# A change to a kernel

A Trainium2 kernel in Tile for eight cores. Each change is traced through the code before it is run; then its result is given, and at the end why.

## The inputs

From the reference program:

~~~python
D_MODEL = 1024
BATCH = 1
SEQ = 256
DEPTH = 2
CHUNK = 64
QBLK = 128
EPS = 1e-6
A_HEADS = 8
A_HEAD_DIM = 64
A_WIDTH = A_HEADS * A_HEAD_DIM
A_DECAY_LORA = 64
A_AAA_LORA = 64
A_GATE_LORA = 128
A_GN_EPS = 64e-5
A_DECAY_SCALE = 0.6065306597126334
A_SHIFT_COLS = 3 * A_WIDTH + A_DECAY_LORA + A_AAA_LORA + A_GATE_LORA
A_SPLIT_POINTS = (A_WIDTH, 2 * A_WIDTH, 3 * A_WIDTH, 3 * A_WIDTH + A_DECAY_LORA,
                  3 * A_WIDTH + A_DECAY_LORA + A_AAA_LORA)
B_HEADS = 8
B_HEAD_DIM = 64
B_WIDTH = B_HEADS * B_HEAD_DIM
C_HEADS = 4
C_QK_DIM = 64
C_V_DIM = 2 * C_QK_DIM
C_QK_COLS = C_HEADS * 2 * C_QK_DIM
C_WIDTH = C_HEADS * C_V_DIM
ROPE_THETA = 500000.0
C_ROT_DIMS = C_QK_DIM // 4
N_BRANCHES = 3
D_FF = 2816
CONV_WIDTH = 3
GROUP_POINTS = (A_SHIFT_COLS,
                A_SHIFT_COLS + 3 * B_WIDTH,
                A_SHIFT_COLS + 3 * B_WIDTH + 2 * C_QK_COLS + C_WIDTH)
IN_COLS = GROUP_POINTS[2] + N_BRANCHES * D_MODEL
def setup_float32(seed: int = 0) -> dict:
    key = jax.random.key(0)
    ks = iter(jax.random.split(key, 40))
    nrm = lambda shape, scale: scale * jax.random.normal(next(ks), shape, jnp.float32)
    L, D = DEPTH, D_MODEL
    return {
        'x': nrm((BATCH, SEQ, D), 1.0),
        'norm_mix_g': 1.0 + nrm((L, D), 0.02),
        'norm_ffn_g': 1.0 + nrm((L, D), 0.02),
        'w_in': nrm((L, D, IN_COLS), D ** -0.5),
        'rwkv_mu': jax.random.uniform(next(ks), (L, A_SHIFT_COLS), jnp.float32),
        'rwkv_w0': nrm((L, A_WIDTH), 0.5),
        'rwkv_w_up': nrm((L, A_DECAY_LORA, A_WIDTH), 0.5 * A_DECAY_LORA ** -0.5),
        'rwkv_a0': nrm((L, A_WIDTH), 0.5),
        'rwkv_a_up': nrm((L, A_AAA_LORA, A_WIDTH), 0.5 * A_AAA_LORA ** -0.5),
        'rwkv_g_up': nrm((L, A_GATE_LORA, A_WIDTH), A_GATE_LORA ** -0.5),
        'rwkv_k_k': 0.85 + nrm((L, A_WIDTH), 0.05),
        'rwkv_k_a': 1.0 + nrm((L, A_WIDTH), 0.05),
        'rwkv_r_k': nrm((L, A_HEADS, A_HEAD_DIM), 0.1),
        'rwkv_ln_w': 1.0 + nrm((L, A_WIDTH), 0.02),
        'rwkv_ln_b': nrm((L, A_WIDTH), 0.02),
        'diff_lambda': nrm((L, 4, C_QK_DIM), 0.1),
        'diff_subln_g': 1.0 + nrm((L, C_V_DIM), 0.02),
        'w_branch_a': nrm((L, A_WIDTH, D), A_WIDTH ** -0.5),
        'w_branch_b': nrm((L, B_WIDTH, D), B_WIDTH ** -0.5),
        'w_branch_c': nrm((L, C_WIDTH, D), C_WIDTH ** -0.5),
        'w_out': nrm((L, D, D), D ** -0.5),
        'ffn_w_up': nrm((L, D, 2 * D_FF), D ** -0.5),
        'ffn_conv_w': nrm((L, CONV_WIDTH, 2 * D_FF), CONV_WIDTH ** -0.5),
        'ffn_conv_b': nrm((L, 2 * D_FF), 0.02),
        'ffn_w_down': nrm((L, D_FF, D), D_FF ** -0.5),
        'norm_final_g': 1.0 + nrm((D,), 0.02),
    }
def setup_float32(seed=0):
    import zlib
    import numpy as np
    out = dict(_drawn_inputs(seed))
    spreads = {}
    factors = {'norm_ffn_g': 2.879,
     'rwkv_k_k': 8.0,
     'rwkv_ln_w': 7.148,
     'rwkv_ln_b': 6.401,
     'diff_lambda': 5.249,
     'diff_subln_g': 4.801,
     'ffn_conv_b': 2.954,
     'norm_final_g': 2.794}
    for name, (base, spread) in spreads.items():
        noise = np.random.default_rng([zlib.crc32(name.encode()), seed]).standard_normal(out[name].shape)
        drawn = base * np.exp(spread * noise) if base else spread * noise
        out[name] = __import__('jax').numpy.asarray(drawn.astype(out[name].dtype))
    for name, factor in factors.items():
        out[name] = (out[name] * factor).astype(out[name].dtype)
    return out
def setup_inputs():
    return {k: jnp.asarray(v).astype(jnp.bfloat16) for k, v in setup_float32(0).items()}
~~~

## The kernel

This version passes the check below. Parts that the changes do not touch are left out, as marked.

~~~python
from contextlib import ExitStack
import numpy as np
import ml_dtypes
import concourse.bass as bass
from concourse import mybir
F32 = mybir.dt.float32
BF = mybir.dt.bfloat16
ACTF = mybir.ActivationFunctionType
ALU = mybir.AluOpType
AX = mybir.AxisListType
ALL = ("core_a", "core_b", "hbm")
L = 2
DBG = False
KAP = 0.6065306597126334 / 2.0
NEG = -1.0e30
def input_shard_spec():
    s = {}
    for n in ("rwkv_w0", "rwkv_a0", "rwkv_k_k", "rwkv_k_a", "rwkv_ln_w", "rwkv_ln_b", "norm_ffn_g"):
        s[n] = (None, ALL)
    for n in ("rwkv_w_up", "rwkv_a_up", "rwkv_g_up", "w_branch_a", "w_branch_b", "w_branch_c", "w_out", "ffn_w_down"):
        s[n] = (None, None, ALL)
    s["rwkv_r_k"] = (None, ALL, None)
    s["norm_final_g"] = (ALL,)
    return s
def _consts():
    i = np.arange(128)
    eye = (i[:, None] == i[None, :]).astype(np.float32)
    ge = (i[:, None] >= i[None, :]).astype(np.float32)
    lt = (i[:, None] < i[None, :]).astype(np.float32)
    le = (i[:, None] <= i[None, :]).astype(np.float32)
# ... lines 31 to 56 left out
    per = []
# ... lines 58 to 63 left out
    per = np.stack(per).astype(ml_dtypes.bfloat16)
    return off, tab, per
def kernel(tc, ins, outs):
    nc = tc.nc
    with ExitStack() as es:
        sb = es.enter_context(tc.sbuf_pool(name="sb", bufs=1))
        pp = es.enter_context(tc.psum_pool(name="pp", bufs=1))
        _body(tc, nc, ins, outs[0], sb, pp, es)
def _body(tc, nc, ins, out, sb, pp, es):
    V, S, G, T, SP = nc.vector, nc.scalar, nc.gpsimd, nc.tensor, nc.sync
# ... lines 74 to 83 left out
    NB = {"nq": 4, "Ts": 2, "gt": 3, "e": 2, "sl": 2, "xsg": 2, "stp": 2, "dgr": 1,
          }
    def sbt(shape, dt, name):
        cnt[0] += 1
        nb = int(np.prod(shape[1:])) * (4 if dt == F32 else 2)
        if name in ("xt", "xg0", "xsc", "of"):
            return sb.tile(shape, dt, name=f"{name}_{cnt[0]}", tag="big", bufs=3)
        if inlayer[0]:
            return sb.tile(shape, dt, name=f"{name}_{cnt[0]}", tag=name, bufs=NB.get(name, 1))
        return sb.tile(shape, dt, name=f"{name}_{cnt[0]}")
    alt = {"pj": 0, "pa": 0, "px": 0, "pb": 0}
    def ps(tag, shape=None, dt=F32):
        cnt[0] += 1
        shape = shape or [128, 256]
        full = [128, 512] if dt == F32 else [128, 1024]
        if tag in alt:
            alt[tag] ^= 1
            tag = f"{tag}{alt[tag]}"
        t = pp.tile(full, dt, name=f"{tag}_{cnt[0]}", tag=tag, bufs=1)
        n = int(np.prod(shape[1:]))
        v = t[0:shape[0], 0:n]
        if len(shape) == 3:
            v = v.rearrange("p (a b) -> p a b", a=shape[1])
        return v
    def mm(o, l, r, start, stop, **kw):
        return T.matmul(o, lhsT=l, rhs=r, start=start, stop=stop, **kw)
    NT = tab_np.shape[1]
    eye = sbt([128, 128], BF, "eye")
# ... lines 112 to 114 left out
    per = sbt([128, 512], BF, "per")
    def C(n):
        o, w = off[n]
        return tab[:, o:o + w]
# ... lines 119 to 146 left out
    FT = [(0, 128), (128, 128), (256, 96)]
    hold = [None]
    def dma(out, in_):
        d = SP.dma_start(out=out, in_=in_)
        if hold[0] is not None:
            tc.add_manual_dep(d.ins, hold[0].ins.name, mybir.DependencyInfo(mybir.DependencyClass.Sync, mybir.DependencyReason.DATA),
                              reason="load in the gap between two exchanges")
            hold[0] = None
    def load_win(l, names):
        src = ins["w_in"][l]
        for n in names:
            c, wd, base, mul = groups[n]
            if mul is None:
                sl = src[:, base:base + wd]
            elif mul == "c":
                sl = src[:, bass.ds(chead * 128 + base, wd)]
            else:
                sl = src[:, bass.ds(pid * mul + base, wd)]
            dma(out=ws[l].win[:, :, c:c + wd], in_=sl.rearrange("(k p) c -> p k c", p=128))
    def load_br(l):
        w = ws[l]
        SP.dma_start(out=w.wc[:], in_=ins["w_branch_c"][l].rearrange("(h p) c -> p h c", p=128))
        for n, t in (("w_branch_b", w.wb), ("w_branch_a", w.wa)):
            for i in range(2):
                SP.dma_start(out=t[64 * i:64 * i + 64, :, :], in_=ins[n][l].rearrange("(h p) c -> p h c", p=64))
        SP.dma_start(out=w.wo[:], in_=ins["w_out"][l].rearrange("(h p) c -> p h c", p=128))
    def load_up(l, gs=(0, 1)):
        for g in gs:
            dma(out=ws[l].up[:, :, 352 * g:352 * g + 352],
                in_=ins["ffn_w_up"][l][:, bass.ds(pid * 352 + 2816 * g, 352)].rearrange("(k p) c -> p k c", p=128))
    def load_dn(l, ts=(0, 1, 2)):
        for t in ts:
            fo, fw = FT[t]
            dma(out=ws[l].dn[0:fw, t, :, :],
                in_=ins["ffn_w_down"][l].rearrange("(r q) c -> q r c", r=8)[fo:fo + fw])
# ... lines 182 to 188 left out
    lnw = sbt([128, L, 64], BF, "lnw")
    lnb = sbt([128, L, 64], BF, "lnb")
    dlam = sbt([128, L, 4, 64], BF, "dlam")
    MAN = {mybir.EngineType.SP, mybir.EngineType.PE, mybir.EngineType.DVE, mybir.EngineType.Activation, mybir.EngineType.Pool}
# ... lines 193 to 197 left out
    S.dma_start(out=prow[0:8, :], in_=ins["norm_mix_g"][0].rearrange("(k p) -> k p", p=128))
    for l in range(L):
        S.dma_start(out=prow[8 + 2 * l:10 + 2 * l, :], in_=ins["rwkv_mu"][l, 1536:1792].rearrange("(w c) -> w c", w=2))
    V.memset(wup[:], 0.0)
    G.dma_start(out=p64[:, 0:192].rearrange("l (g c) -> l g c", g=3),
                in_=ins["rwkv_mu"][:, 0:1536].rearrange("l (g c) -> l g c", g=3)[:, :, bass.ds(gpid * 64, 64)])
    for i, n in enumerate(("rwkv_a0", "rwkv_k_k", "rwkv_k_a")):
        G.dma_start(out=p64[:, 192 + 64 * i:256 + 64 * i], in_=ins[n][:, :])
    G.dma_start(out=p64[:, 384:448], in_=ins["rwkv_r_k"][:, 0, :])
    G.dma_start(out=aup[64:128, :, :], in_=ins["rwkv_a_up"][:, :, :].rearrange("l p c -> p l c"))
    G.dma_start(out=wup[0:64, :, :], in_=ins["rwkv_w_up"][:, :, :].rearrange("l p c -> p l c"))
    G.dma_start(out=wup[64:65, :, :], in_=ins["rwkv_w0"][:, :].rearrange("(o l) c -> o l c", o=1))
# ... lines 210 to 243 left out
    omt = sbt([128, 386], F32, "omt")
# ... lines 245 to 256 left out
    fst = sbt([128, 1], F32, "fst")
# ... lines 258 to 273 left out
    def bcast(n, src, l):
        dst = exs[n][:]
        s = cc.sems[semi[0]]
        semi[0] += 1
        inc = cc.remote_dma_broadcast_einops(dst, src, remote_sem=s, repeat="R p f -> S p R f")
        cc.wait_inc(s, inc, acquire=[dst])
        if DBG:
            d = nc.dram_tensor(f"dbg_ex{n}{l}", list(dst.shape), F32 if n[0] == "S" else BF)
            SP.dma_start(out=d[:], in_=dst)
        return exs[n]
    def tr_small(dst, src, n):
        T.transpose(dst, src, eye[0:n, 0:n])
    def warm(n, src, bank="pj"):
        p = ps(bank)
        for _ in range(n):
            mm(p, src[:, 0:128], src, True, True)
    dact = sbt([128, 2], F32, "dact")
    def preload(func, src):
        S.activation(out=dact[0:64, 0:1], in_=src[0:64], func=func)
    warm(18, padded["PB"][:])
# ... lines 294 to 302 left out
        S.activation(out=junk[:], in_=xt[:, tb, :], func=ACTF.Square, accum_out=ss0[:, tb:tb + 1])
# ... lines 304 to 307 left out
        V.tensor_scalar(out=xg0[:, k, :], in0=p, scalar1=pcol[:, k:k + 1], scalar2=None, op0=ALU.mult)
# ... lines 309 to 318 left out
    V.tensor_scalar(out=omu[:], in0=pcol[:, 14:18], scalar1=-1.0, scalar2=1.0, op0=ALU.mult, op1=ALU.add)
    okr = sbt([128, 4], F32, "okr")
    V.tensor_scalar(out=okr[:, 0:2], in0=p64c[:, 0:2], scalar1=-1.0, scalar2=1.0, op0=ALU.mult, op1=ALU.add)
    V.tensor_scalar(out=okr[0:64, 2:4], in0=p64c[0:64, 2:4], scalar1=-1.0, scalar2=1.0, op0=ALU.mult, op1=ALU.add)
    def mucol(l, i, j):
        if i in (0, 3):
            t, c = (pcol, 14) if j == 0 else (omu, 0)
            c += 2 * l + (i == 3)
        else:
            t, c = (p64c, 0) if j == 0 else (okr, 0)
            c += l + 2 * (i == 2)
        return t[:, c:c + 1]
    aum = padded["aum"]
    def build_md(l, E, idx):
        for i in idx:
            n = 64 if i == 2 else 128
            for j in range(2):
                sc = mucol(l, i, j)
                if E is S:
                    S.activation(out=md[l][0:n, i, j, 0:n], in_=eye[0:n, 0:n], func=ACTF.Copy, scale=sc[0:n])
                else:
                    E.tensor_scalar(out=md[l][0:n, i, j, 0:n], in0=eye[0:n, 0:n], scalar1=sc[0:n], scalar2=None, op0=ALU.mult)
    def build_aum(l, E):
        for j in range(2):
            E.tensor_scalar(out=aum[64:128, l, j, 0:64], in0=aup[64:128, l, :], scalar1=mucol(l, 0, j)[64:128], scalar2=None, op0=ALU.mult)
    build_md(0, S, (0, 1))
    der = sbt([64, 5, L], F32, "der")
    V.tensor_scalar(out=der[:, 0, :], in0=p64c[0:64, 6:8], scalar1=-1.0, scalar2=None, op0=ALU.mult)
    V.tensor_scalar(out=der[:, 1, :], in0=p64c[0:64, 6:8], scalar1=0.5, scalar2=None, op0=ALU.mult)
    V.tensor_scalar(out=der[:, 2, :], in0=p64c[0:64, 4:6], scalar1=0.5, scalar2=None, op0=ALU.mult)
    V.tensor_scalar(out=der[:, 3, :], in0=p64c[0:64, 8:10], scalar1=0.5, scalar2=None, op0=ALU.mult)
    V.tensor_scalar(out=der[:, 4, :], in0=p64c[0:64, 8:10], scalar1=-0.5, scalar2=1.0, op0=ALU.mult, op1=ALU.add)
    rkc = sbt([128, L], BF, "rkc")
# ... lines 352 to 354 left out
    def make_rs(ss):
        ve = sbt([128, 2], F32, "ve0")
        V.tensor_scalar(out=ve[:], in0=ss, scalar1=1.0 / 1024.0, scalar2=1e-6, op0=ALU.mult, op1=ALU.add)
        vr = sbt([128, 2], F32, "vr0")
        G.tensor_tensor(out=vr[:], in0=ve[:], in1=mhalf[:], op=ALU.pow)
        return vr
    def after(inst, first):
        tc.add_manual_dep(inst.ins, first.ins.name, mybir.DependencyInfo(mybir.DependencyClass.NoSync, mybir.DependencyReason.DATA),
                          reason="order on one engine")
    def bc_rs(vr, name, bank="pb"):
        dgr = sbt([128, 2, 128], F32, "dgr")
        for tb in range(2):
            V.tensor_scalar(out=dgr[:, tb, :], in0=eye[:], scalar1=vr[:, tb:tb + 1], scalar2=None, op0=ALU.mult)
        p = ps(bank)
        T.matmul(p, lhsT=onesf[:], rhs=dgr[:].rearrange("p a b -> p (a b)"), start=True, stop=True)
        rs = sbt([128, 256], F32, name)
        S.copy(rs[:], p)
        return rs
    ssn = ss0
    guh = sbt([128, L, 64], BF, "guh")
    nlam, subgs = [], []
# ... lines 376 to 380 left out
    def lam_pool():
        G.tensor_scalar(out=guh[:], in0=gup[:], scalar1=0.5, scalar2=None, op0=ALU.mult)
        d4 = dlam[:].rearrange("p l a c -> p (l a) c")
        G.tensor_tensor(out=pr[:], in0=d4[:, 0:4 * L:2, :], in1=d4[:, 1:4 * L:2, :], op=ALU.mult)
    def lam_pe():
        ppr2 = ps("pj0", [128, 6], BF)
        tr_small(ppr2, prow2[:, :], 6)
        V.tensor_copy(pcol[:, 8:14], ppr2)
    def lam_sum():
        V.tensor_reduce(out=lsm[:], in_=pr[:], axis=AX.X, op=ALU.add)
        S.activation(out=lex[:].rearrange("p l a -> p (l a)"), in_=lsm[:], func=ACTF.Exp)
    def lam_fin():
        V.tensor_tensor(out=nl[:], in0=lex[:, :, 1], in1=lex[:, :, 0], op=ALU.subtract)
        for l in range(L):
            linit = 0.8 - 0.6 * float(np.exp(-0.3 * l))
            V.tensor_scalar(out=nl[:, l:l + 1], in0=nl[:, l:l + 1], scalar1=-linit, scalar2=None, op0=ALU.add)
            V.tensor_scalar(out=subg[:, l:l + 1], in0=pcol[:, 12 + l:13 + l], scalar1=1.0 - linit, scalar2=None, op0=ALU.mult)
            nlam.append(nl[:, l:l + 1])
            subgs.append(subg[:, l:l + 1])
# ... lines 400 to 406 left out
        G.tensor_scalar(out=gfh[:], in0=pcol[:, 9:11], scalar1=0.5, scalar2=None, op0=ALU.mult)
# ... lines 408 to 416 left out
    def dg_list(l):
        def one(j, t):
            fw = FT[t % 3][1]
            return lambda: V.tensor_scalar(out=dg[0:fw, j, t, 0:fw], in0=eye[0:fw, 0:fw], scalar1=cw[0:fw, t, l * 3 + j:l * 3 + j + 1], scalar2=None,
                                           op0=ALU.mult)
        return [one(j, t) for t in (0, 3, 1, 4, 2, 5) for j in range(3)]
# ... lines 423 to 426 left out
    for l in range(L):
        w = ws[l]
        PAR, PB, PK, kq, tdw, ZT, th = [padded[n] for n in ("PAR", "PB", "PK", "kq", "tdw", "ZT", "th")]
        v2 = lambda t: t.rearrange("p (c t) -> p c t", c=2)
        lt, le, ml = C("mar")[:, 0:128], C("mar")[:, 128:256], None
        bc2 = lambda t: t.unsqueeze(1).to_broadcast([128, 2, 128])
        fq = []
        def fill(n):
            while n > 0 and fq:
                if fq.pop(0)():
                    n -= 1
        lastmm = [None]
        def pmm(*args, **kw):
            def f():
                lastmm[0] = mm(*args, **kw)
                return True
            return f
        def proj(c, pt, rhs, n=None):
            n = n or (lambda k: rhs[:, k, :])
            return [pmm(pt, w.win[:, k, c:c + 128], n(k), k == 0, k == 7) for k in range(8)]
        def run(fs):
            for f in fs:
                f()
        def mixmm(o, idx, b):
            mm(o, md[l][:, idx, 0, :], b[:, 0:256], True, False)
            mm(o, md[l][:, idx, 1, :], b[:, 1:257], False, True)
        def vbproj(c, pt):
            return [pmm(pt, xall[:, k, c * 128:(c + 1) * 128], w.win[:, k, 832:1024], k == 0, k == 7) for k in range(8)]
        if True:
# ... lines 456 to 458 left out
            pp0 = ps("pj0")
            fdd = proj(128, pp0, xall)
            run(fdd[0:1])
            if l > 0:
                hold[0] = lastmm[0]
                load_win(l, ("cq", "v", "qb", "kb", "vb", "cv", "ga", "gb", "gc"))
                load_br(l)
                load_up(l)
                load_dn(l)
            run(fdd[1:8])
            pp1 = ps("pj1")
            run(proj(0, pp1, xall))
            vr = make_rs(ssn[:])
            rs = bc_rs(vr, "rs", "pb1")
            if l == 0:
                build_md(0, G, (2, 3))
            pck = ps("pb0")
# ... lines 476 to 487 left out
            pk = ps("px1")
# ... lines 489 to 500 left out
            pcq = ps("pj0", [128, 128])
# ... lines 502 to 522 left out
            prk = ps("pb0")
# ... lines 524 to 541 left out
            pvq = ps("pj1")
            fvq = proj(384, pvq, xall)
            run(fvq[0:5])
            p1 = ps("pa0", [128, 2, 128])
            for c in range(2):
                mm(p1[:, c, :], PB[:, c * 128:(c + 1) * 128], PAR[:, c, 0, :], True, True)
            run(fvq[5:8])
            pvb = ps("pb1", [128, 2, 192])
            fvb = vbproj(0, pvb[:, 0, :]) + vbproj(1, pvb[:, 1, :])
            LMB = sbt([128, 2, 128], BF, "LMB")
            for c in range(2):
                V.scalar_tensor_tensor(out=LMB[:, c, :], in0=p1[:, c, :], scalar=n2r[:, c:c + 1], in1=lt, op0=ALU.mult, op1=ALU.mult)
            plc0 = ps("pa1", [128, 128], BF)
            plc1 = ps("pj0", [128, 128], BF)
            lc = sbt([128, 2, 128], BF, "lc")
            P, Pt = [lc[:, 0, :], lc[:, 1, :]], [LMB[:, 0, :], LMB[:, 1, :]]
            T.transpose(plc0, LMB[:, 0, :], eye[:])
            run(fvb[0:2])
            T.transpose(plc1, LMB[:, 1, :], eye[:])
            V.tensor_copy(lc[:, 0, :], plc0)
            S.copy(lc[:, 1, :], plc1)
            kp = sbt([64, 256], BF, "kp")
            V.tensor_tensor(out=kp[:], in0=pk[0:64, :], in1=km[:], op=ALU.mult)
            run(fvb[2:4])
            sq = [None, None]
            def square(i, c):
                pq = ps(("pa0", "pa1")[c], [128, 2, 128])
                mm(pq[:, 1, :], P[c], Pt[c], True, True)
                if i < 5:
                    mm(pq[:, 0, :], Pt[c], P[c], True, True)
                sq[c] = pq
            def evac(i, c):
                nq = sbt([128, 2, 128], BF, "nq")
                ev = V.tensor_copy if c == 0 else S.copy
                if i < 5:
                    ev(nq[:], sq[c])
                else:
                    ev(nq[:, 1, :], sq[c][:, 1, :])
                P[c], Pt[c] = nq[:, 0, :], nq[:, 1, :]
            Ts = [None]
            def tcopy():
                t_ = sbt([128, 2, 128], BF, "Ts")
                S.copy(t_[:], Tp)
                Ts[0] = t_
            def tmul():
                for c in range(2):
                    mm(Tp[:, c, :], P[c], Ts[0][:, c, :], False, True, skip_group_check=True)
            square(0, 0)
            square(0, 1)
            Tp = ps("pj0", [128, 2, 128])
# ... lines 592 to 600 left out
            tmul()
            prq = ps("pb0", [128, 128])
            mm(prq, C("rope"), cqs[:], True, True)
            run(fvb[4:6])
            kr_ = sbt([128, 256], BF, "ro")
            G.tensor_tensor(out=kr_[:], in0=rak[:], in1=rbk[:], op=ALU.add)
            evac(1, 0)
            evac(1, 1)
            tcopy()
            V.tensor_tensor(out=b2[:, 1:257], in0=pvq, in1=rs[:], op=ALU.mult)
            fd = sbt([64, 1], F32, "fd")
            V.tensor_tensor(out=fd[:], in0=pcum[:, 1, 128:129], in1=fd0[:], op=ALU.subtract)
            square(2, 0)
            square(2, 1)
            tmul()
            run(fvb[6:9])
            evac(2, 0)
            evac(2, 1)
            tcopy()
            V.tensor_tensor(out=PK[0:64, :], in0=kp[:], in1=E1i[:], op=ALU.mult)
            rbq = sbt([128, 128], BF, "rbq")
            V.tensor_tensor(out=rbq[:], in0=prq, in1=per[:, 384:512], op=ALU.mult)
            pv = ps("pj1", [128, 2, 64])
            for c in range(2):
# ... lines 625 to 628 left out
            tmul()
            vt = vtz[:, :, 0:64]
            S.copy(vt, pv)
            p2 = ps("px0", [128, 2, 128])
            for c in range(2):
                mm(p2[:, c, :], PK[:, c * 128:(c + 1) * 128], PAR[:, c, 0, :], True, True)
            for m in range(2):
                G.tensor_tensor(out=qr_[m * 64:(m + 1) * 64, m, :], in0=raq[m * 64:(m + 1) * 64, :], in1=rbq[m * 64:(m + 1) * 64, :], op=ALU.add)
            G.tensor_tensor(out=rkk[0:64, :], in0=rsb[:], in1=kp[:], op=ALU.mult)
            if l == 0:
                lam_pool()
# ... lines 640 to 642 left out
            LMK = sbt([128, 2, 128], BF, "LMK")
            V.tensor_tensor(out=LMK[:], in0=p2, in1=bc2(lt), op=ALU.mult)
            square(4, 0)
            square(4, 1)
            tmul()
            pqk = ps("pj1")
            fkb = proj(448, pqk, xsc)
            run(fkb[0:3])
            evac(4, 0)
            evac(4, 1)
            tcopy()
            V.tensor_tensor(out=PAR[0:64, :, 1, :], in0=v2(rsb[:]), in1=v2(E1[:]), op=ALU.mult)
            pR = ps("px0", [128, 192])
            for c in range(2):
                mm(pR[:, c * 64:c * 64 + 64], LMK[:, c, :], vt[:, c, :], True, True)
            mm(pR[:, 128:192], PAR[:, 1, 0, :], eye[:, 0:64], True, True)
            Rs = sbt([128, 192], BF, "Rs")
            square(5, 0)
            square(5, 1)
            tmul()
            S.copy(Rs[:], pR)
            run(fkb[3:5])
            p2r = ps("px1", [128, 2, 128])
            for c in range(2):
                mm(p2r[:, c, :], PK[:, c * 128:(c + 1) * 128], PAR[:, c, 1, :], True, True)
# ... lines 668 to 676 left out
            mm(pR2, eye[:], Rs[:], True, True)
            mm(pR2[:, 0:64], Pt[0], Rs[:, 0:64], False, True, skip_group_check=True)
            mm(pR2[:, 64:192], Pt[1], Rs[:, 64:192], False, True, skip_group_check=True)
            pbt = ps("pa0", [128, 2, 128], BF)
            T.transpose(pbt[:, 0, :], PB[:, 0:128], eye[:])
            T.transpose(pbt[:, 1, :], PK[:, 0:128], eye[:])
            pcs = ps("pb0", [128, 2, 256])
            for m in range(2):
                mm(pcs[:, m, :], eye[:], per[:, 0:256], True, False)
                mm(pcs[:, m, :], qr_[:, m, :], kr_[:], False, True)
            Rp = sbt([128, 192], BF, "Rp")
            S.copy(Rp[:], pR2)
            bt = sbt([128, 2, 128], BF, "bt")
            S.copy(bt[:], pbt)
            Tf = Ts[0]
            pU0 = ps("pj0", [128, 64])
            mm(pU0, Tf[:, 0, :], Rp[:, 0:64], True, True)
            pzt = ps("pa1", [128, 128])
            mm(pzt, Rp[:, 64:192], Tf[:, 1, :], True, True)
            p1r = ps("px1", [128, 2, 128])
            for c in range(2):
                mm(p1r[:, c, :], PB[:, c * 128:(c + 1) * 128], PAR[:, c, 1, :], True, True)
            nm = sbt([128, 2], F32, "nm")
            U0 = sbt([128, 64], BF, "U0")
            V.tensor_reduce(out=nm[:], in_=pcs, axis=AX.X, op=ALU.max)
            V.tensor_scalar(out=U0[:], in0=pU0, scalar1=n2r[:, 0:1], scalar2=None, op0=ALU.mult)
            V.tensor_scalar(out=nm[:], in0=nm[:], scalar1=-0.125, scalar2=None, op0=ALU.mult)
            S.copy(ZT[0:64, :], pzt[64:128, :])
            run(fkb[5:7])
            pS = ps("pj0", [128, 64])
            mm(pS, bt[:, 1, :], vt[:, 0, :], True, False)
            mm(pS, bt[:, 0, :], U0[:], False, True)
            pU1 = ps("pa1", [128, 64])
            mm(pU1, Tf[:, 1, :], Rp[:, 64:128], True, False)
            run(fkb[7:8])
            LMBr = sbt([128, 2, 128], BF, "LMBr")
            V.tensor_tensor(out=LMBr[:], in0=p1r, in1=bc2(le), op=ALU.mult)
            S0 = sbt([128, 64], BF, "S0")
            V.tensor_scalar(out=S0[:], in0=pS, scalar1=fst[:], scalar2=None, op0=ALU.mult)
            S.copy(kBp[64:128, ::-1], pqk[64:128, :])
            pz_ = ps("pj1", [128, 384])
            mm(pU1, ZT[:], S0[:], False, True)
            mm(pz_, eye[:], C("negb"), True, True)
            mm(pz_[:, 0:128], qB[:, 1:129], kBp[:, 128:256], False, True, skip_group_check=True)
            mm(pz_[:, 128:384], qB[:, 129:257], kBp[:], False, True, skip_group_check=True)
            sums = sbt([128, 2], F32, "sums")
            es_ = []
            for m in range(2):
                e_ = sbt([128, 256], BF, "e")
                S.activation(out=e_[:], in_=pcs[:, m, :], func=ACTF.Exp, scale=0.125, bias=nm[:, m:m + 1], accum_out=sums[:, m:m + 1])
                es_.append(e_)
            U1 = sbt([128, 64], BF, "U1")
            V.tensor_scalar(out=U1[:], in0=pU1, scalar1=n2r[:, 1:2], scalar2=None, op0=ALU.mult)
            po0 = ps("px0", [128, 64])
            mm(po0, LMKr[:, 0, :], vt[:, 0, :], True, False)
            mm(po0, LMBr[:, 0, :], U0[:], False, True)
            po1 = ps("pa0", [128, 64])
            mm(po1, LMKr[:, 1, :], vt[:, 1, :], True, False)
            mm(po1, PAR[:, 1, 1, :], S0[:], False, False)
            mm(po1, LMBr[:, 1, :], U1[:], False, True)
            if l == 0:
                lam_pe()
            S.activation(out=omt[:, 1:129], in_=pz_[:, 0:128], func=ACTF.Tanh, scale=0.0625)
            S.activation(out=omt[:, 130:386], in_=pz_[:, 128:384], func=ACTF.Tanh, scale=0.0625)
            pdgl = ps("px1")
            fdg = proj(256, pdgl, xsc)
            run(fdg[0:5])
            po = [po0, po1]
            if l == 0:
                lam_fin()
            rc = sbt([128, 1], F32, "rc")
            V.reciprocal(rc[:], sums[:, 1:2])
            st6 = sbt([128, 2, 6], F32, "st6")
            mv = sbt([128, 2, 2], F32, "mv")
            V.bn_stats(out=st6[:, 0, :], in_=po[0])
            qn = sbt([128, 1], F32, "qn")
            V.scalar_tensor_tensor(out=qn[:], in0=sums[:, 0:1], scalar=nlam[l], in1=rc[:], op0=ALU.mult, op1=ALU.mult)
            V.bn_stats(out=st6[:, 1, :], in_=po[1])
            At = sbt([128, 256], BF, "At")
            V.scalar_tensor_tensor(out=At[:], in0=es_[1][:], scalar=qn[:], in1=es_[0][:], op0=ALU.mult, op1=ALU.add)
            om = sbt([128, 386], F32, "om")
            V.tensor_scalar(out=om[:, 1:386], in0=omt[:, 1:386], scalar1=-0.5, scalar2=0.5, op0=ALU.mult, op1=ALU.add)
            for c in range(2):
                V.bn_aggr(out=mv[:, c, :], in_=st6[:, c, :])
            ve = sbt([128, 2], F32, "ve")
            V.tensor_scalar(out=ve[:], in0=mv[:, :, 1], scalar1=64e-5, scalar2=None, op0=ALU.add)
            vrg = sbt([128, 2], F32, "vrg")
            G.tensor_tensor(out=vrg[:], in0=ve[:], in1=mhalf[:, 0:2], op=ALU.pow)
            V.tensor_tensor_scan(out=Rb[:, 1:386], data0=om[:, 1:386], data1=sep[:, 1:386], initial=1.0, op0=ALU.mult, op1=ALU.add)
            vbc = sbt([128, 2, 192], BF, "vbc")
            pat = ps("pb0", [128, 2, 128], BF)
            for c in range(2):
                T.transpose(pat[:, c, :], At[:, c * 128:(c + 1) * 128], eye[:])
            run(fdg[5:8])
            ATs = sbt([128, 2, 128], BF, "ATs")
            run(fvb[9:16])
            S.copy(ATs[:], pat)
            S.copy(b3[:, 1:257], pdgl)
            for c in range(2):
                S.activation(out=vbc[:, c, :], in_=pvb[:, c, :], func=ACTF.Copy, scale=vr[:, c:c + 1])
            pdg = ps("pj0")
            mixmm(pdg, 3, b3)
            pgg = ps("px1", [128, 2, 256])
            fgt = proj(1024, pgg[:, 0, :], xsc) + proj(1152, pgg[:, 1, :], xsc)
            run(fgt[0:2])
            poc = ps("pb0", [128, 128])
            for c in range(2):
                mm(poc, ATs[:, c, :], vbc[:, c, 64:192], c == 0, c == 1)
            sgt = sbt([128, 256], BF, "sgt")
            S.activation(out=sgt[:], in_=pdg, func=ACTF.Tanh, scale=0.5)
            osq = sbt([128, 128], BF, "osq")
            ms = sbt([128, 1], F32, "ms")
            S.activation(out=osq[:], in_=poc, func=ACTF.Square, scale=128.0 ** -0.5, accum_out=ms[:])
            pg = ps("pj0", [128, 2, 66])
            for c in range(2):
                mm(pg[:, c, 0:64], sgt[:, c * 128:(c + 1) * 128], guh[:, l, :], True, False)
                mm(pg[:, c, 0:64], C("ones"), guh[:, l, :], False, True)
                mm(pg[:, c, 64:65], rkk[:, c * 128:(c + 1) * 128], rkc[:, l:l + 1], True, True)
            gb_ = sbt([128, 2, 66], F32, "gb")
            S.copy(gb_[:, :, 0:65], pg[:, :, 0:65])
            ABt = sbt([128, 3, 128], BF, "ABt")
            s2 = sbt([128, 1], F32, "s2")
            V.scalar_tensor_tensor(out=s2[:], in0=sums[:, 0:1], scalar=1e-6, in1=sums[:, 0:1], op0=ALU.mult, op1=ALU.mult)
            V.tensor_tensor(out=ABt[:, 0, ::-1], in0=Rb[:, 0:128], in1=Rb[:, 1:129], op=ALU.subtract)
            V.tensor_tensor(out=ABt[:, 1:3, :].rearrange("p a b -> p (a b)")[:, ::-1], in0=Rb[:, 129:385], in1=Rb[:, 130:386], op=ALU.subtract)
            s3 = sbt([128, 1], F32, "s3")
            V.tensor_tensor(out=s3[:], in0=s2[:], in1=ms[:], op=ALU.add)
            vsr = sbt([128, 1], F32, "vsr")
            G.tensor_tensor(out=vsr[:], in0=s3[:], in1=mhalf[:, 0:1], op=ALU.pow)
            pab = ps("pj1", [128, 3, 128], BF)
            for c in range(3):
                T.transpose(pab[:, c, :], ABt[:, c, :], eye[:])
            run(fgt[2:4])
            w1 = sbt([128, 2, 64], F32, "w1")
            b1_ = sbt([128, 2, 64], F32, "b1")
            for c in range(2):
                V.scalar_tensor_tensor(out=b1_[:, c, :], in0=vt[:, c, :], scalar=gb_[:, c, 64:65], in1=lnb[:, l, :], op0=ALU.mult, op1=ALU.add)
            b2_ = sbt([128, 2, 64], F32, "b2")
            G.tensor_tensor(out=b2_[:], in0=b1_[:], in1=gb_[:, :, 0:64], op=ALU.mult)
            V.tensor_tensor(out=w1[:], in0=gb_[:, :, 0:64], in1=lnw[:, l, :].unsqueeze(1).to_broadcast([128, 2, 64]), op=ALU.mult)
            AB = sbt([128, 3, 128], BF, "AB")
            S.copy(AB[:], pab)
            oy = sbt([128, 128], BF, "oy")
            S.activation(out=oy[:], in_=poc, func=ACTF.Copy, scale=vsr[:])
            y = sbt([128, 2, 64], BF, "y")
            t1 = sbt([128, 2, 64], F32, "t1")
            for c in range(2):
                V.scalar_tensor_tensor(out=t1[:, c, :], in0=po[c], scalar=mv[:, c, 0:1], in1=w1[:, c, :], op0=ALU.subtract, op1=ALU.mult)
            pob = ps("pj1", [128, 128])
# ... lines 826 to 830 left out
            pyc = ps("pb1", [128, 128], BF)
# ... lines 832 to 847 left out
                    pgt = ps("pj0")
# ... lines 849 to 860 left out
            pmC = ps("px0")
            for h in range(4):
                i_ = mm(pmC.rearrange("p (a t) -> p a t", a=2), w.wc[:, h, :], exBC[:, 2 * h:2 * h + 2, 0:128], h == 0, h == 3)
                if l == 0 and h == 0:
                    hold[0] = i_
                    load_up(0, (1,))
            mC = sbt([128, 256], F32, "mC")
            V.scalar_tensor_tensor(out=mC[:], in0=gts[2][:], scalar=1.0, in1=pmC, op0=ALU.add, op1=ALU.mult)
            mB = sbt([128, 256], F32, "mB")
            for i in range(2):
                pmB = ps(("pb0", "pb1")[i], [128, 128])
                for h in range(8):
                    mm(pmB, w.wb[64 * i:64 * i + 64, h, :], exBC[64 * i:64 * i + 64, h, 128:256], h == 0, h == 7)
# ... lines 874 to 890 left out
            dgs = dg_list(l)
            run(dgs[0:10])
            pw = ps("pa0")
            for k in range(8):
                i_ = mm(pw, w.wo[:, k, :], exM[:, k, :], k == 0, k == 7)
                if l == 0 and k == 0:
                    hold[0] = i_
                    load_dn(0, (0,))
            payx = sbt([128, 256], BF, "payx")
            V.scalar_tensor_tensor(out=payx[:], in0=pw, scalar=gfh[:, l:l + 1], in1=xsg[:], op0=ALU.mult, op1=ALU.add)
            x1 = bcast("X1", payx[:], l)
            xs1 = sbt([128, 256], F32, "xs1")
            V.scalar_tensor_tensor(out=xs1[:], in0=pw, scalar=0.5, in1=xs[:], op0=ALU.mult, op1=ALU.add)
            def stats(xsv, n, filler=()):
                sqs = sbt([128, 256], BF, "sqs")
                S.activation(out=sqs[:], in_=xsv, func=ACTF.Square)
                pst = ps("pb0", [128, 2])
# ... lines 908 to 923 left out
            def up(t, gi, bank):
                fo, fw = FT[t]
                pu = ps(bank)
                for k in range(8):
                    i_ = mm(pu[0:fw, :], w.up[:, k, gi * 352 + fo:gi * 352 + fo + fw], x1[:, k, :], k == 0, k == 7)
                    if l + 1 < L and t == 0 and gi == 0 and k == 0:
                        hold[0] = i_
                        load_dn(l, (1, 2))
                        load_win(l + 1, ("dd", "k", "r"))
                pus[t, gi] = pu
            def uev(t, gi):
                fw = FT[t][1]
                V.tensor_tensor(out=ubuf[gi * 3 + t][0:fw, 2:258], in0=pus[t, gi][0:fw, :], in1=rs1[0:fw, :], op=ALU.mult)
            pcv = {}
            def conv(t, gi, bank):
                fw = FT[t][1]
                pc2 = ps(bank)
                for j in range(3):
                    mm(pc2[0:fw, :], dg[0:fw, j, gi * 3 + t, 0:fw], ubuf[gi * 3 + t][0:fw, j:j + 256], j == 0, j == 2)
                pcv[t, gi] = pc2
            acts = {}
            def silu(t):
                fw = FT[t][1]
                sl_ = sbt([128, 256], BF, "sl")
                S.activation(out=sl_[0:fw, :], in_=pcv[t, 0][0:fw, :], func=ACTF.Silu, bias=cw[0:fw, t, 6 + l:7 + l])
                acts[t] = sl_
            def glu(t):
                fw = FT[t][1]
                act = sbt([128, 256], BF, f"act{t}")
                i_ = V.scalar_tensor_tensor(out=act[0:fw, :], in0=pcv[t, 1][0:fw, :], scalar=cw[0:fw, 3 + t, 6 + l:7 + l], in1=acts[t][0:fw, :],
                                       op0=ALU.add, op1=ALU.mult)
                acts[t] = act
                if l + 1 < L and t == 2:
                    hold[0] = i_
                    load_win(l + 1, ("ck",))
                return bcast(f"F{t}", act[0:fw, :], l)
            exF = {}
            pd = ps("px0")
            def down(t):
                fw = FT[t][1]
                for r in range(8):
                    mm(pd, w.dn[0:fw, t, r, :], exF[t][:, r, :], t == 0 and r == 0, t == 2 and r == 7)
# ... lines 966 to 1015 left out
        V.tensor_scalar(out=of[:, tb, 0:512], in0=pf[:, 0:512], scalar1=vr[:, tb:tb + 1], scalar2=None, op0=ALU.mult)
        S.activation(out=of[:, tb, 512:1024], in_=pf[:, 512:1024], func=ACTF.Copy, scale=vr[:, tb:tb + 1])
        SP.dma_start(out=out[0, tb * 128:(tb + 1) * 128, :], in_=of[:, tb, :])
~~~

## The check

Each version is built for the chip and then run in the instruction-level simulator with its race detector on. The run must end, and the outputs must be finite and agree with the reference within bounds. A version can fail by a data race, a semaphore race, a deadlock, NaN or inf, wrong values, a read of memory that it has not written, or a refusal by the build. The simulator fills memory that was never written with NaN and refuses most reads of bytes that still belong to an earlier tile. Tile gives a tile its slot at its first write; tiles of one tag take their slots in the order in which the code first writes them, while other ready work may be reordered; a deadlock over slots is found when the kernel is built. The race detector takes semaphore waits and drains, with what follows from them, as order. Queue order serves between TensorE's matmuls and transposes, except in the row-tile case below; on another engine it does not order a compute instruction's write after an earlier compute instruction's read, whatever the distance. It also counts as data races, when nothing orders them, two engines on one PSUM bank and 32-partition quadrant, reads included; two matmuls from different row tiles of one tiling mode into one bank and quadrant; and two Pool instructions in which different Q7 cores both read or both write the same 16 partitions, the cores being counted from each operand's start partition. A wait on an engine's compute instruction covers its earlier compute instructions. Most reads of SBUF or PSUM bytes last written under another tensor's name are refused, padding included.

## Change 1, to the kernel above

~~~diff
--- before.py
+++ after.py
@@ -463,8 +463,7 @@
                 hold[0] = lastmm[0]
                 load_win(l, ("cq", "v", "qb", "kb", "vb", "cv", "ga", "gb", "gc"))
                 load_br(l)
-                load_up(l)
-                load_dn(l)
+                load_up(l, (0,))
             run(fdd[1:8])
             pp1 = ps("pj1")
             run(proj(0, pp1, xall))
@@ -546,8 +545,6 @@
             for c in range(2):
                 mm(p1[:, c, :], PB[:, c * 128:(c + 1) * 128], PAR[:, c, 0, :], True, True)
             run(fvq[5:8])
-            pvb = ps("pb1", [128, 2, 192])
-            fvb = vbproj(0, pvb[:, 0, :]) + vbproj(1, pvb[:, 1, :])
             LMB = sbt([128, 2, 128], BF, "LMB")
             for c in range(2):
                 V.scalar_tensor_tensor(out=LMB[:, c, :], in0=p1[:, c, :], scalar=n2r[:, c:c + 1], in1=lt, op0=ALU.mult, op1=ALU.mult)
@@ -556,13 +553,11 @@
             lc = sbt([128, 2, 128], BF, "lc")
             P, Pt = [lc[:, 0, :], lc[:, 1, :]], [LMB[:, 0, :], LMB[:, 1, :]]
             T.transpose(plc0, LMB[:, 0, :], eye[:])
-            run(fvb[0:2])
             T.transpose(plc1, LMB[:, 1, :], eye[:])
             V.tensor_copy(lc[:, 0, :], plc0)
             S.copy(lc[:, 1, :], plc1)
             kp = sbt([64, 256], BF, "kp")
             V.tensor_tensor(out=kp[:], in0=pk[0:64, :], in1=km[:], op=ALU.mult)
-            run(fvb[2:4])
             sq = [None, None]
             def square(i, c):
                 pq = ps(("pa0", "pa1")[c], [128, 2, 128])
@@ -601,7 +596,9 @@
             tmul()
             prq = ps("pb0", [128, 128])
             mm(prq, C("rope"), cqs[:], True, True)
-            run(fvb[4:6])
+            pqk = ps("px1")
+            fkb = proj(448, pqk, xsc)
+            run(fkb[0:2])
             kr_ = sbt([128, 256], BF, "ro")
             G.tensor_tensor(out=kr_[:], in0=rak[:], in1=rbk[:], op=ALU.add)
             evac(1, 0)
@@ -613,7 +610,7 @@
             square(2, 0)
             square(2, 1)
             tmul()
-            run(fvb[6:9])
+            run(fkb[2:5])
             evac(2, 0)
             evac(2, 1)
             tcopy()
@@ -632,6 +629,7 @@
             p2 = ps("px0", [128, 2, 128])
             for c in range(2):
                 mm(p2[:, c, :], PK[:, c * 128:(c + 1) * 128], PAR[:, c, 0, :], True, True)
+            run(fkb[5:6])
             for m in range(2):
                 G.tensor_tensor(out=qr_[m * 64:(m + 1) * 64, m, :], in0=raq[m * 64:(m + 1) * 64, :], in1=rbq[m * 64:(m + 1) * 64, :], op=ALU.add)
             G.tensor_tensor(out=rkk[0:64, :], in0=rsb[:], in1=kp[:], op=ALU.mult)
@@ -645,9 +643,10 @@
             square(4, 0)
             square(4, 1)
             tmul()
-            pqk = ps("pj1")
-            fkb = proj(448, pqk, xsc)
-            run(fkb[0:3])
+            run(fkb[6:8])
+            pdgl = ps("pb1")
+            fdg = proj(256, pdgl, xsc)
+            run(fdg[0:1])
             evac(4, 0)
             evac(4, 1)
             tcopy()
@@ -661,7 +660,8 @@
             square(5, 1)
             tmul()
             S.copy(Rs[:], pR)
-            run(fkb[3:5])
+            S.copy(kBp[64:128, ::-1], pqk[64:128, :])
+            run(fdg[1:3])
             p2r = ps("px1", [128, 2, 128])
             for c in range(2):
                 mm(p2r[:, c, :], PK[:, c * 128:(c + 1) * 128], PAR[:, c, 1, :], True, True)
@@ -680,51 +680,55 @@
             pbt = ps("pa0", [128, 2, 128], BF)
             T.transpose(pbt[:, 0, :], PB[:, 0:128], eye[:])
             T.transpose(pbt[:, 1, :], PK[:, 0:128], eye[:])
-            pcs = ps("pb0", [128, 2, 256])
-            for m in range(2):
-                mm(pcs[:, m, :], eye[:], per[:, 0:256], True, False)
-                mm(pcs[:, m, :], qr_[:, m, :], kr_[:], False, True)
             Rp = sbt([128, 192], BF, "Rp")
             S.copy(Rp[:], pR2)
             bt = sbt([128, 2, 128], BF, "bt")
             S.copy(bt[:], pbt)
+            pcs = ps("pb0", [128, 2, 256])
+            def score(m):
+                mm(pcs[:, m, :], eye[:], per[:, 0:256], True, False)
+                mm(pcs[:, m, :], qr_[:, m, :], kr_[:], False, True)
+            score(0)
             Tf = Ts[0]
             pU0 = ps("pj0", [128, 64])
             mm(pU0, Tf[:, 0, :], Rp[:, 0:64], True, True)
             pzt = ps("pa1", [128, 128])
             mm(pzt, Rp[:, 64:192], Tf[:, 1, :], True, True)
+            score(1)
             p1r = ps("px1", [128, 2, 128])
             for c in range(2):
                 mm(p1r[:, c, :], PB[:, c * 128:(c + 1) * 128], PAR[:, c, 1, :], True, True)
             nm = sbt([128, 2], F32, "nm")
             U0 = sbt([128, 64], BF, "U0")
+            V.tensor_scalar(out=U0[:], in0=pU0, scalar1=n2r[:, 0:1], scalar2=None, op0=ALU.mult)
             V.tensor_reduce(out=nm[:], in_=pcs, axis=AX.X, op=ALU.max)
-            V.tensor_scalar(out=U0[:], in0=pU0, scalar1=n2r[:, 0:1], scalar2=None, op0=ALU.mult)
             V.tensor_scalar(out=nm[:], in0=nm[:], scalar1=-0.125, scalar2=None, op0=ALU.mult)
             S.copy(ZT[0:64, :], pzt[64:128, :])
-            run(fkb[5:7])
             pS = ps("pj0", [128, 64])
             mm(pS, bt[:, 1, :], vt[:, 0, :], True, False)
             mm(pS, bt[:, 0, :], U0[:], False, True)
             pU1 = ps("pa1", [128, 64])
             mm(pU1, Tf[:, 1, :], Rp[:, 64:128], True, False)
-            run(fkb[7:8])
-            LMBr = sbt([128, 2, 128], BF, "LMBr")
-            V.tensor_tensor(out=LMBr[:], in0=p1r, in1=bc2(le), op=ALU.mult)
-            S0 = sbt([128, 64], BF, "S0")
-            V.tensor_scalar(out=S0[:], in0=pS, scalar1=fst[:], scalar2=None, op0=ALU.mult)
-            S.copy(kBp[64:128, ::-1], pqk[64:128, :])
             pz_ = ps("pj1", [128, 384])
-            mm(pU1, ZT[:], S0[:], False, True)
             mm(pz_, eye[:], C("negb"), True, True)
             mm(pz_[:, 0:128], qB[:, 1:129], kBp[:, 128:256], False, True, skip_group_check=True)
             mm(pz_[:, 128:384], qB[:, 129:257], kBp[:], False, True, skip_group_check=True)
+            S0 = sbt([128, 64], BF, "S0")
+            V.tensor_scalar(out=S0[:], in0=pS, scalar1=fst[:], scalar2=None, op0=ALU.mult)
+            LMBr = sbt([128, 2, 128], BF, "LMBr")
+            V.tensor_tensor(out=LMBr[:], in0=p1r, in1=bc2(le), op=ALU.mult)
+            mm(pU1, ZT[:], S0[:], False, True)
+            run(fdg[3:6])
             sums = sbt([128, 2], F32, "sums")
             es_ = []
-            for m in range(2):
+            def soft(m):
                 e_ = sbt([128, 256], BF, "e")
                 S.activation(out=e_[:], in_=pcs[:, m, :], func=ACTF.Exp, scale=0.125, bias=nm[:, m:m + 1], accum_out=sums[:, m:m + 1])
                 es_.append(e_)
+            soft(0)
+            S.activation(out=omt[:, 1:129], in_=pz_[:, 0:128], func=ACTF.Tanh, scale=0.0625)
+            soft(1)
+            S.activation(out=omt[:, 130:386], in_=pz_[:, 128:384], func=ACTF.Tanh, scale=0.0625)
             U1 = sbt([128, 64], BF, "U1")
             V.tensor_scalar(out=U1[:], in0=pU1, scalar1=n2r[:, 1:2], scalar2=None, op0=ALU.mult)
             po0 = ps("px0", [128, 64])
@@ -734,71 +738,75 @@
             mm(po1, LMKr[:, 1, :], vt[:, 1, :], True, False)
             mm(po1, PAR[:, 1, 1, :], S0[:], False, False)
             mm(po1, LMBr[:, 1, :], U1[:], False, True)
+            run(fdg[6:8])
+            S.copy(b3[:, 1:257], pdgl)
             if l == 0:
                 lam_pe()
-            S.activation(out=omt[:, 1:129], in_=pz_[:, 0:128], func=ACTF.Tanh, scale=0.0625)
-            S.activation(out=omt[:, 130:386], in_=pz_[:, 128:384], func=ACTF.Tanh, scale=0.0625)
-            pdgl = ps("px1")
-            fdg = proj(256, pdgl, xsc)
-            run(fdg[0:5])
+            pvb = ps("px1", [128, 2, 192])
+            fvb = vbproj(0, pvb[:, 0, :]) + vbproj(1, pvb[:, 1, :])
+            run(fvb[0:6])
             po = [po0, po1]
             if l == 0:
                 lam_fin()
+            om = sbt([128, 386], F32, "om")
             rc = sbt([128, 1], F32, "rc")
-            V.reciprocal(rc[:], sums[:, 1:2])
             st6 = sbt([128, 2, 6], F32, "st6")
             mv = sbt([128, 2, 2], F32, "mv")
             V.bn_stats(out=st6[:, 0, :], in_=po[0])
+            V.reciprocal(rc[:], sums[:, 1:2])
+            V.bn_stats(out=st6[:, 1, :], in_=po[1])
             qn = sbt([128, 1], F32, "qn")
-            V.scalar_tensor_tensor(out=qn[:], in0=sums[:, 0:1], scalar=nlam[l], in1=rc[:], op0=ALU.mult, op1=ALU.mult)
-            V.bn_stats(out=st6[:, 1, :], in_=po[1])
+            V.scalar_tensor_tensor(out=qn[:], in0=sums[:, 0:1], scalar=nlam[l][:], in1=rc[:], op0=ALU.mult, op1=ALU.mult)
+            V.bn_aggr(out=mv[:, 0, :], in_=st6[:, 0, :])
             At = sbt([128, 256], BF, "At")
             V.scalar_tensor_tensor(out=At[:], in0=es_[1][:], scalar=qn[:], in1=es_[0][:], op0=ALU.mult, op1=ALU.add)
-            om = sbt([128, 386], F32, "om")
+            V.bn_aggr(out=mv[:, 1, :], in_=st6[:, 1, :])
             V.tensor_scalar(out=om[:, 1:386], in0=omt[:, 1:386], scalar1=-0.5, scalar2=0.5, op0=ALU.mult, op1=ALU.add)
-            for c in range(2):
-                V.bn_aggr(out=mv[:, c, :], in_=st6[:, c, :])
             ve = sbt([128, 2], F32, "ve")
             V.tensor_scalar(out=ve[:], in0=mv[:, :, 1], scalar1=64e-5, scalar2=None, op0=ALU.add)
             vrg = sbt([128, 2], F32, "vrg")
             G.tensor_tensor(out=vrg[:], in0=ve[:], in1=mhalf[:, 0:2], op=ALU.pow)
             V.tensor_tensor_scan(out=Rb[:, 1:386], data0=om[:, 1:386], data1=sep[:, 1:386], initial=1.0, op0=ALU.mult, op1=ALU.add)
             vbc = sbt([128, 2, 192], BF, "vbc")
+            pdg = ps("pb1")
+            mixmm(pdg, 3, b3)
             pat = ps("pb0", [128, 2, 128], BF)
             for c in range(2):
                 T.transpose(pat[:, c, :], At[:, c * 128:(c + 1) * 128], eye[:])
-            run(fdg[5:8])
+            run(fvb[6:16])
+            sgt = sbt([128, 256], BF, "sgt")
+            S.activation(out=sgt[:], in_=pdg, func=ACTF.Tanh, scale=0.5)
             ATs = sbt([128, 2, 128], BF, "ATs")
-            run(fvb[9:16])
             S.copy(ATs[:], pat)
-            S.copy(b3[:, 1:257], pdgl)
+            pg = ps("pj0", [128, 2, 66])
+            for c in range(2):
+                mm(pg[:, c, 0:64], sgt[:, c * 128:(c + 1) * 128], guh[:, l, :], True, False)
+                mm(pg[:, c, 0:64], C("ones"), guh[:, l, :], False, True)
+                mm(pg[:, c, 64:65], rkk[:, c * 128:(c + 1) * 128], rkc[:, l:l + 1], True, True)
             for c in range(2):
                 S.activation(out=vbc[:, c, :], in_=pvb[:, c, :], func=ACTF.Copy, scale=vr[:, c:c + 1])
-            pdg = ps("pj0")
-            mixmm(pdg, 3, b3)
+            gb_ = sbt([128, 2, 66], F32, "gb")
+            S.copy(gb_[:, :, 0:65], pg[:, :, 0:65])
             pgg = ps("px1", [128, 2, 256])
             fgt = proj(1024, pgg[:, 0, :], xsc) + proj(1152, pgg[:, 1, :], xsc)
-            run(fgt[0:2])
             poc = ps("pb0", [128, 128])
             for c in range(2):
                 mm(poc, ATs[:, c, :], vbc[:, c, 64:192], c == 0, c == 1)
-            sgt = sbt([128, 256], BF, "sgt")
-            S.activation(out=sgt[:], in_=pdg, func=ACTF.Tanh, scale=0.5)
             osq = sbt([128, 128], BF, "osq")
             ms = sbt([128, 1], F32, "ms")
             S.activation(out=osq[:], in_=poc, func=ACTF.Square, scale=128.0 ** -0.5, accum_out=ms[:])
-            pg = ps("pj0", [128, 2, 66])
-            for c in range(2):
-                mm(pg[:, c, 0:64], sgt[:, c * 128:(c + 1) * 128], guh[:, l, :], True, False)
-                mm(pg[:, c, 0:64], C("ones"), guh[:, l, :], False, True)
-                mm(pg[:, c, 64:65], rkk[:, c * 128:(c + 1) * 128], rkc[:, l:l + 1], True, True)
-            gb_ = sbt([128, 2, 66], F32, "gb")
-            S.copy(gb_[:, :, 0:65], pg[:, :, 0:65])
             ABt = sbt([128, 3, 128], BF, "ABt")
             s2 = sbt([128, 1], F32, "s2")
             V.scalar_tensor_tensor(out=s2[:], in0=sums[:, 0:1], scalar=1e-6, in1=sums[:, 0:1], op0=ALU.mult, op1=ALU.mult)
             V.tensor_tensor(out=ABt[:, 0, ::-1], in0=Rb[:, 0:128], in1=Rb[:, 1:129], op=ALU.subtract)
             V.tensor_tensor(out=ABt[:, 1:3, :].rearrange("p a b -> p (a b)")[:, ::-1], in0=Rb[:, 129:385], in1=Rb[:, 130:386], op=ALU.subtract)
+            w1 = sbt([128, 2, 64], F32, "w1")
+            b1_ = sbt([128, 2, 64], F32, "b1")
+            for c in range(2):
+                V.scalar_tensor_tensor(out=b1_[:, c, :], in0=vt[:, c, :], scalar=gb_[:, c, 64:65], in1=lnb[:, l, :], op0=ALU.mult, op1=ALU.add)
+            b2_ = sbt([128, 2, 64], F32, "b2")
+            G.tensor_tensor(out=b2_[:], in0=b1_[:], in1=gb_[:, :, 0:64], op=ALU.mult)
+            V.tensor_tensor(out=w1[:], in0=gb_[:, :, 0:64], in1=lnw[:, l, :].unsqueeze(1).to_broadcast([128, 2, 64]), op=ALU.mult)
             s3 = sbt([128, 1], F32, "s3")
             V.tensor_tensor(out=s3[:], in0=s2[:], in1=ms[:], op=ALU.add)
             vsr = sbt([128, 1], F32, "vsr")
@@ -807,13 +815,6 @@
             for c in range(3):
                 T.transpose(pab[:, c, :], ABt[:, c, :], eye[:])
             run(fgt[2:4])
-            w1 = sbt([128, 2, 64], F32, "w1")
-            b1_ = sbt([128, 2, 64], F32, "b1")
-            for c in range(2):
-                V.scalar_tensor_tensor(out=b1_[:, c, :], in0=vt[:, c, :], scalar=gb_[:, c, 64:65], in1=lnb[:, l, :], op0=ALU.mult, op1=ALU.add)
-            b2_ = sbt([128, 2, 64], F32, "b2")
-            G.tensor_tensor(out=b2_[:], in0=b1_[:], in1=gb_[:, :, 0:64], op=ALU.mult)
-            V.tensor_tensor(out=w1[:], in0=gb_[:, :, 0:64], in1=lnw[:, l, :].unsqueeze(1).to_broadcast([128, 2, 64]), op=ALU.mult)
             AB = sbt([128, 3, 128], BF, "AB")
             S.copy(AB[:], pab)
             oy = sbt([128, 128], BF, "oy")
@@ -861,9 +862,9 @@
             pmC = ps("px0")
             for h in range(4):
                 i_ = mm(pmC.rearrange("p (a t) -> p a t", a=2), w.wc[:, h, :], exBC[:, 2 * h:2 * h + 2, 0:128], h == 0, h == 3)
-                if l == 0 and h == 0:
+                if h == 0:
                     hold[0] = i_
-                    load_up(0, (1,))
+                    load_up(l, (1,))
             mC = sbt([128, 256], F32, "mC")
             V.scalar_tensor_tensor(out=mC[:], in0=gts[2][:], scalar=1.0, in1=pmC, op0=ALU.add, op1=ALU.mult)
             mB = sbt([128, 256], F32, "mB")
@@ -893,9 +894,9 @@
             pw = ps("pa0")
             for k in range(8):
                 i_ = mm(pw, w.wo[:, k, :], exM[:, k, :], k == 0, k == 7)
-                if l == 0 and k == 0:
+                if k == 0:
                     hold[0] = i_
-                    load_dn(0, (0,))
+                    load_dn(l, (0,))
             payx = sbt([128, 256], BF, "payx")
             V.scalar_tensor_tensor(out=payx[:], in0=pw, scalar=gfh[:, l:l + 1], in1=xsg[:], op0=ALU.mult, op1=ALU.add)
             x1 = bcast("X1", payx[:], l)
@@ -926,9 +927,10 @@
                 pu = ps(bank)
                 for k in range(8):
                     i_ = mm(pu[0:fw, :], w.up[:, k, gi * 352 + fo:gi * 352 + fo + fw], x1[:, k, :], k == 0, k == 7)
-                    if l + 1 < L and t == 0 and gi == 0 and k == 0:
+                    if t == 0 and gi == 0 and k == 0:
                         hold[0] = i_
                         load_dn(l, (1, 2))
+                    if l + 1 < L and t == 0 and gi == 0 and k == 0:
                         load_win(l + 1, ("dd", "k", "r"))
                 pus[t, gi] = pu
             def uev(t, gi):
~~~

### Trace

1. The diff, hunk by hunk.
 - Layer-1 prefetch: `load_up(l)` becomes `load_up(l, (0,))`; `load_dn(l)` is dropped.
 - `pvb`/`fvb` leave bank `pb1`, along with their early pieces `fvb[0:9]`.
 - `pqk`/`fkb` move from `pj1` to `px1` and start after `prq`: pieces 0:2, 2:5, 5:6, 6:8.
 - `pdgl`/`fdg` move from `px1` to `pb1`: pieces 0:1, 1:3, 3:6, 6:8.
 - The `kBp` copy moves ahead of `p2r`. `pcs` is filled by `score(0)` and `score(1)`. `U0` now precedes the max.
 - `pz_` is issued before `S0`; the Exp and Tanh activations alternate through `soft`.
 - `S.copy(b3[:, 1:257], pdgl)` moves up; `pvb` is now on `px1`, pieces 0:6 and 6:16.
 - The vector statistics are reordered, with `nlam[l][:]`; `pdg` moves to `pb1`; `sgt`, `pg` and `gb_` move up.
 - `run(fgt[0:2])` is deleted after `fgt` is made on `pgg` (`px1`).
 - `w1`, `b1_`, `b2_` move up.
 - Loads of `up` half 1 and of `dn` are issued in both layers.

2. The loads. For l = 1, half 0 of `up` comes in the prefetch, and half 1 at `if h == 0: ... load_up(l, (1,))`. `dn` tile 0 comes in the `w.wo` loop, and tiles 1 and 2 at `t == 0 and gi == 0 and k == 0`. Does a reader precede its load in code? `up(t, gi, bank)` reads half 1 after the `pmC` loop, and `down(t)` follows `up(0, 0)` because it needs `exF`. For l = 0 the same calls are made as before. Each `hold[0]` names a matmul already issued, so the DMA waits on an earlier instruction. All three `dn` tiles and both `up` halves are still loaded once in layer 1.

3. `pqk` on `px1`. The previous printed holder is `pk`, whose last printed reader is `V.tensor_tensor(out=kp[:], in0=pk[0:64, :], ...)`, in code before `pqk`. The pieces are 0:2, 2:5, 5:6 and 6:8: eight matmuls, k = 0 with start and k = 7 with stop. Its reader `S.copy(kBp[64:128, ::-1], pqk[64:128, :])` now stands before `p2r = ps("px1", ...)`. Could the next `px1` tile be written while `pqk` is still to be accumulated, which would lock up? The printed lines between show `pj1`, `px0`, `pa0` and `pa1` only. The few left-out lines there are unseen and carry no weight in the verdict. `kBp` is next read by the `pz_` matmuls, after the copy.

4. `pdgl` on `pb1`. Pieces 0:1, 1:3, 3:6, 6:8 count 1 + 2 + 3 + 2 = 8, complete. `S.copy(b3[:, 1:257], pdgl)` follows piece 7. Then `pdg = ps("pb1")` is first written by `mixmm(pdg, 3, b3)`, which needs `b3` anyway; `sgt` reads it, and `pyc = ps("pb1", ...)` comes later. The chain on this bank is in code order.

5. `pcs`, `pz_` and `pj0`. `score(0)` writes columns 0:256 with start, then accumulates; `score(1)` starts columns 256:512. The second start clears written bits over the bank, but group 0 has already ended, so no later accumulation depends on its bits. `pU0` in `pj0` is read by `U0` before `pS` is first written; `pS` is read by `S0` before `ppr2` or `pg` takes `pj0`. `pU1` has its start from `Tf`/`Rp` and its stop after `ZT` and `S0`; the `pz_` matmuls between are on `pj1`. This place holds.

6. Softmax and small operands. `soft(0)` and `soft(1)` take two `e` tiles, and `"e": 2` gives two slots. `sums[:, 1:2]` is read by `V.reciprocal` after `soft(1)` in code. `nlam[l][:]` is a full slice of a `[128, 1]` access pattern filled in `lam_fin`, called earlier in the same layer-0 pass. `om` is created before its write. Nothing is read before its writer here.

7. `pvb` on `px1`. `p1r` held `px1` and is read by `LMBr`, in code before `pvb`. The pieces 0:6 and 6:16 total 16. `fvb[0:8]` writes `pvb[:, 0, :]`, columns 0 to 191 of the bank. `fvb[8]` starts group 1 in columns 192 to 383. By the PSUM page of the Trainium skill, that start clears the written bits of the whole bank and then sets those of the columns written. After `fvb[15]` the state is: bits clear in 0 to 191, set in 192 to 383, all bytes last written under `pvb`. `vbc` reads both groups before `pgg` takes the bank.

8. `pgg` on the same bank. `fgt = proj(1024, pgg[:, 0, :], xsc) + proj(1152, pgg[:, 1, :], xsc)`. Piece 0 is the k = 0 matmul, the only one with `start` for `pgg[:, 0, :]`; piece 1 is k = 1. The diff removes `run(fgt[0:2])`. Is it run anywhere else? No added line names `fgt`. The next printed use is the unchanged `run(fgt[2:4])` after the `pab` transposes, so the k = 2 matmul is the first instruction issued on `pgg`. The passing version ran 0:2 once just before, and left-out lines further down cannot place a piece ahead of this one.

9. What piece 2 does. `pmm(pt, ..., k == 0, k == 7)` at k = 2 gives start False and stop False, with no `skip_group_check`. Elsewhere the code passes `skip_group_check=True` where it adds to a group already stopped, as on `Tp`, `pR2` and `pz_`; here no group of `pgg` was ever started. The output is columns 0 to 255. Columns 0 to 191 have clear bits and are overwritten. Columns 192 to 255 have set bits from `pvb[:, 1, 0:64]`, so the matmul adds to what is there. That addition reads bytes last written under `pvb`, which the check refuses as another tile's data.

10. Can any schedule change this? TensorE writes of `pvb` must precede `vbc`, and `vbc` must precede the release of `px1` to `pgg`. `poc`, `pab` and the transposes between are on `pb0` and `pj1`, so they touch no written bit of this bank. The state at piece 2 is therefore the one in step 7, already in layer 0. Were the stale read tolerated, the gate in columns 0 to 255 would still lack two of its eight contraction tiles and carry foreign sums in 64 columns, giving wrong finite values.

11. Remaining moves. `pg` reads `sgt` after its Tanh; `gb_` is written before `b1_`, `b2_` and `w1`; `lnb` and `lnw` are loaded tiles. `ATs` is copied before `poc` reuses `pb0`. These hold.

12. Weighing. The only fault found is the missing opening pair of `fgt`, met on every schedule in layer 0. It is likeliest to show first as an accumulation into a tile never started, reading the bytes left by `pvb`. A refusal by the matmul group check is the second possibility, and wrong values the third. The forecast is a failure by a read of another tile's data.

Verdict before the run: it reads memory that it has not written, or goes out of bounds (chance of passing: 3 in 100).

### Result

The version read memory that it had not written, or went out of bounds.

~~~text
concourse.bass_interp.WorkerFailure: Worker process crashed during simulation: 1 (exit code 1), 2 (exit code 1), 3 (exit code 1), 4 (exit code 1), 5 (exit code 1), 6 (exit code 1), 7 (exit code 1), 8 (exit code 1)
Worker 1 raised RuntimeError: Attempt to read data for psum tensor px1_218_774 (id: 64) accessed memory that's potentially conflicting with
- px1_202_711 (line 102, id: 60)
(The other workers' errors are in this exception's `raised`, and on stderr.)
~~~

## Trying a fix

Steps 8 and 9 found this fault. `px1_218` is `pgg`, sixteen numbered tiles after `pvb`, which is `px1_202`: the unstarted `fgt[2]` adds onto `pvb`'s columns 192 to 255. Widening the surviving `fgt[2:4]` call supplies the start and k = 1, and keeps the early call deleted.

~~~diff
--- before.py
+++ after.py
@@ -815,5 +815,5 @@
             for c in range(3):
                 T.transpose(pab[:, c, :], ABt[:, c, :], eye[:])
-            run(fgt[2:4])
+            run(fgt[0:4])
             AB = sbt([128, 3, 128], BF, "AB")
             S.copy(AB[:], pab)
~~~

`fgt[0]` now starts `pgg` with columns 0 to 255 overwritten, and pieces 1 to 3 add onto it, so nothing of `pvb` is read. The first write of `pgg` still follows both `vbc` copies, and no tile or bank is added. What remains is a fault hidden later: the unseen pieces of `fgt`, or the layer-1 loads of `up` and `dn` at their new places. The build already accepted those, so a pass is likely. Chance of passing: 88 in 100.

The patched version passed the check.

The run confirms that the missing opening pair was the fault, and that the build and the simulator accept the rest of the change beside it; it tested no hunk alone, and the patched version was not run on a chip. The patch cures the fault: both missing contraction tiles are back and the group starts properly. It gives up nothing of the change; `run(fgt[0:2])` right after `fgt` is made would be another place to mend.

## Why change 1 failed

The deciding rule is on the PSUM page of the Trainium skill: a matmul without the start flag adds where the written bit is set and overwrites where it is clear. The refusal of another tile's bytes comes from the message. Before the change, `run(fgt[0:2])` put the starting matmul first on `pgg`. A chip would raise no error, but by that page it would give wrong gate values.

The trace in hindsight. The forecast was right, by the true cause. Steps 8 and 9 decided it.

Step 3 is false at "show `pj1`, `px0`, `pa0` and `pa1` only": `pdgl = ps("pb1")` also lies between `pqk` and `p2r`. `pb1` is not `px1`, so its finding holds. Step 2's "Each `hold[0]` names a matmul" is true of the loads that the diff changes, but not of the one in `glu`, where `hold[0]` names a `V.scalar_tensor_tensor`; the diff leaves that load alone.

Step 9's "a group already stopped, as on `Tp`" and step 6's `[128, 1]` for `nlam` rest on left-out lines; so does step 2's order of `down`.

The result settles step 12's doubt: the build accepted the unstarted group, and the simulator stopped at the read. The patched version passed, so no second fault showed behind it.

To carry over. When a change interleaves pieces of a matmul list among other work, add up the slices that are run for each list, and check that the piece with `start=True` comes first in its accumulation group, since an earlier tile may have left written bits set in the bank.
